# A change to a kernel

A Trainium2 kernel in Tile. Each change is traced through the code before it is run; then its result is given, and at the end why.

## The inputs

From the reference program:

~~~python
D_MODEL = 2048
BATCH = 1
SEQ = 256
DEPTH = 2
HEAD_DIM = 64
MIX_WIDTH = D_MODEL
RW_WIDTH = MIX_WIDTH // 2
AT_WIDTH = MIX_WIDTH - RW_WIDTH
RW_HEADS = RW_WIDTH // HEAD_DIM
AT_HEADS = AT_WIDTH // HEAD_DIM
GQA_GROUP = 4
AT_KV_HEADS = AT_HEADS // GQA_GROUP
KV_WIDTH = AT_KV_HEADS * HEAD_DIM
DECAY_RANK = max(32, int(round(1.8 * D_MODEL ** 0.5 / 32)) * 32)
ICLR_RANK = DECAY_RANK
WINDOW = 128
BLOCK = 128
ROPE_THETA = 10000.0
NORM_EPS = 1e-6
LNX_EPS = 64e-5
RW_SHIFT_WIDTH = 3 * RW_WIDTH + DECAY_RANK + ICLR_RANK
IN_COLS = RW_SHIFT_WIDTH + RW_WIDTH + AT_WIDTH + 2 * KV_WIDTH + AT_WIDTH
kernel_name = "hybrid_rwkv7_swa_sink_encoder"
_drawn_inputs = setup_inputs
def setup_inputs(seed: int = 0) -> dict:
    key = jax.random.key(seed)
    ks = jax.random.split(key, 18)
    f32 = jnp.float32
    nrm = lambda k, shape, s: jax.random.normal(k, shape, f32) * s
    x = nrm(ks[0], (BATCH, SEQ, D_MODEL), 1.0)
    positions = (jnp.arange(SEQ, dtype=jnp.int32)[None, :]
                 + jax.random.randint(ks[1], (BATCH, 1), 0, 1024, dtype=jnp.int32))
    norm_g = 1.0 + nrm(ks[2], (DEPTH, D_MODEL), 0.02)
    w_in = nrm(ks[3], (DEPTH, D_MODEL, IN_COLS), D_MODEL ** -0.5)
    shift_mu = jax.random.uniform(ks[4], (DEPTH, 2, RW_SHIFT_WIDTH), f32, 0.0, 0.5)
    profile = jnp.tile(-6.5 + 5.0 * jnp.linspace(0.0, 1.0, HEAD_DIM, dtype=f32) ** 0.85, RW_HEADS)
    w0 = profile + nrm(ks[5], (DEPTH, 2, RW_WIDTH), 0.1)
    decay_up = nrm(ks[6], (DEPTH, 2, DECAY_RANK, RW_WIDTH), 0.5 * DECAY_RANK ** -0.5)
    a0 = nrm(ks[7], (DEPTH, 2, RW_WIDTH), 0.1)
    iclr_up = nrm(ks[8], (DEPTH, 2, ICLR_RANK, RW_WIDTH), 0.5 * ICLR_RANK ** -0.5)
    k_k = 0.85 + nrm(ks[9], (DEPTH, RW_WIDTH), 0.02)
    k_a = 1.0 + nrm(ks[10], (DEPTH, RW_WIDTH), 0.02)
    r_k = nrm(ks[11], (DEPTH, RW_HEADS, HEAD_DIM), 0.1)
    lnx_g = 1.0 + nrm(ks[12], (DEPTH, RW_WIDTH), 0.02)
    lnx_b = nrm(ks[13], (DEPTH, RW_WIDTH), 0.02)
    sink = nrm(ks[14], (DEPTH, AT_HEADS), 0.5)
    w_out = nrm(ks[15], (DEPTH, MIX_WIDTH, D_MODEL), MIX_WIDTH ** -0.5)
    final_g = 1.0 + nrm(ks[16], (D_MODEL,), 0.02)
    return {"x": x, "positions": positions, "norm_g": norm_g, "w_in": w_in, "shift_mu": shift_mu,
            "w0": w0, "decay_up": decay_up, "a0": a0, "iclr_up": iclr_up, "k_k": k_k, "k_a": k_a,
            "r_k": r_k, "lnx_g": lnx_g, "lnx_b": lnx_b, "sink": sink, "w_out": w_out,
            "final_g": final_g}
def setup_inputs(seed=0):
    import zlib
    import numpy as np
    out = dict(_drawn_inputs(seed))
    spreads = {}
    factors = {'decay_up': 4.253,
     'k_k': 5.065,
     'k_a': 4.067,
     'lnx_g': 4.904,
     'lnx_b': 4.629,
     'sink': 8.0,
     'final_g': 2.905}
    for name, (base, spread) in spreads.items():
        noise = np.random.default_rng([zlib.crc32(name.encode()), seed]).standard_normal(out[name].shape)
        drawn = base * np.exp(spread * noise) if base else spread * noise
        out[name] = jnp.asarray(drawn.astype(out[name].dtype))
    for name, factor in factors.items():
        out[name] = (out[name] * factor).astype(out[name].dtype)
    return out
~~~

## The kernel

This version passes the check below. Parts that the changes do not touch are left out, as marked.

~~~python
from contextlib import ExitStack
import numpy as np
import concourse.bass as bass
import concourse.tile as tile
from concourse import mybir
from concourse._compat import with_exitstack
F32 = mybir.dt.float32
F32R = mybir.dt.float32r
F16 = mybir.dt.float16
BF16 = mybir.dt.bfloat16
U8 = mybir.dt.uint8
I32 = mybir.dt.int32
AF = mybir.ActivationFunctionType
ALU = mybir.AluOpType
AX = mybir.AxisListType
PSUM = bass.MemoryType.PSUM
D = 2048
T = 256
DEPTH = 2
RW = 1024
NKT = D // 128
NP = 8
RANK = 96
NORM_EPS = 1e-6
LNX_EPS = 64e-5
CHUNK = 64
NC = T // CHUNK
DECAY_C = -0.5 * float(np.exp(-0.5))
NEG = -1e30
P_NG, P_MU0, P_MU1, P_KK, P_KA, P_RK, P_LG, P_LB, P_A0 = 0, 16, 42, 68, 76, 84, 92, 100, 108
P_N = 124
NSH = 26
QG0 = 2 + 4 * 8 + 2
GROUPS = 32
STAGE_B = [0, 4, 6, 8, 10, 12, 14, 16, 18, 20, 21, 24, 30, 31]
STAGE_I = [0, 1, 4, 6, 8, 10, 12, 14, 16, 18, 20, 21, 24, 26, 28, 28]
STAGE_P = [9, 9, 10, 23, 26, 26, 27, 31]
ATT = [
    [3, 4, 10, 12, 15, 16, 20, 24, 28, 31],
    [0, 2, 3, 6, 8, 10, 12, 16, 18, 19, 20, 24, 24, 28],
    [0, 1, 13, 13, 16, 16, 17, 20, 21, 23, 24, 27, 31, 31, 31],
]
PRIO_B = 95
PREFETCH = 2
def _layout():
    names = ["ident", "ones", "bones", "cen", "gmf", "gmb"]
    off = {n: 128 * i for i, n in enumerate(names)}
    n = 128 * len(names)
    off["inv"] = n
    off["sgn"] = n + 1
# ... lines 51 to 55 left out
    off["eye"] = n
    return off, n + 64
MAGIC = 12582912.0
PI_IN = 3.1415925
def split_const(v, bits, n):
    parts = []
    rest = float(v)
    for i in range(n):
        q = 2.0 ** (int(np.floor(np.log2(abs(rest)))) - bits + 1)
        p = np.round(rest / q) * q if i < n - 1 else float(np.float32(rest))
        parts.append(float(p))
        rest -= p
    return parts
LEVELS = [1, 2, 4, 8, 16, 32]
C_OFF, C_N = _layout()
C_KEEP = C_OFF["band"]
def make_consts():
    c = np.zeros((128, C_N), np.float32)
    r = np.arange(128)
    blk = (r[:, None] // 64 == r[None, :] // 64).astype(np.float32)
    put = lambda n, v: c.__setitem__((slice(None), slice(C_OFF[n], C_OFF[n] + v.shape[1])), v)
    put("ident", np.eye(128, dtype=np.float32))
    put("ones", np.ones((128, 128), np.float32))
    put("bones", blk)
    put("cen", np.eye(128, dtype=np.float32) - blk / 64.0)
    jj, tt = (r % 64)[:, None], np.arange(64)[None, :]
    put("gmf", np.concatenate([jj < tt, jj <= tt], 1).astype(np.float32))
    put("gmb", np.concatenate([jj > tt, jj >= tt], 1).astype(np.float32))
    band = np.zeros((128, 2, 256), np.float32)
    i, k = r[:, None], r[None, :]
    band[:, 0, 128:] = np.where(k <= i, 0.0, NEG)
    band[:, 1, :128] = np.where(k >= i, 0.0, NEG)
# ... lines 88 to 95 left out
    for li, b in enumerate(LEVELS):
        lo = cols[(cols // b) % 2 == 0]
        up = cols[(cols // b) % 2 == 1]
        m[:, li, 0] = row[:, None] // b == lo[None, :] // b + 1
        m[:, li, 1] = row[:, None] // b == up[None, :] // b - 1
    put("lvl", m.reshape(128, -1))
    put("eye", (row[:, None] == cols[None, :]).astype(np.float32))
    return c
@with_exitstack
def hybrid_trunk_kernel(ctx, tc, xT, wi, wv, wo, par, fing, dup, iup, sink, pos, cst, out):
    nc = tc.nc
    V, A, G, PE, SY = nc.vector, nc.scalar, nc.gpsimd, nc.tensor, nc.sync
    def pool(name, bufs, **kw):
        return ctx.enter_context(tc.tile_pool(name=name, bufs=bufs, **kw))
    ctx.enter_context(tc.manual_schedule(engines={mybir.EngineType.PE}))
    cp = pool("cp", 1)
    wrp = pool("wrp", 3)
    wsp = pool("wsp", 2)
    sp = pool("sp", 1)
    big = pool("big", 4)
    dram = pool("dram", 1, space=bass.MemoryType.DRAM)
    ps_main = pool("ps_main", 2, space=PSUM)
    ps_c = pool("ps_c", 1, space=PSUM)
    ps_w = pool("ps_w", 4, space=PSUM)
    def wbank(name):
        return ps_w.tile([128, 512], F32, tag="w", name=name)
    def st(tag, shape, dt=F32, bufs=1):
        return sp.tile([128, *shape], dt, tag=tag, name=tag, bufs=bufs)
    def pick(t, rows, off, *dims):
        a = t[rows]
        return bass.AP(tensor=a.tensor, offset=a.offset + off, ap=[a.ap[0], *dims])
    every = slice(0, 128)
    half = (slice(0, 64), slice(64, 128))
    NL = len(LEVELS)
    PR = cp.tile([128, DEPTH, P_N], F32, name="PR")
    C = cp.tile([128, C_KEEP], F32, name="C")
    cc = lambda n, w=128: C[:, C_OFF[n] : C_OFF[n] + w]
    ident, ones, bones, cen = (cc(n) for n in ("ident", "ones", "bones", "cen"))
    gm = (cc("gmf"), cc("gmb"))
    def bigt(dt, name):
        return big.tile([128, NKT, T], dt, tag="big", name=name)
    def x_split(XH, XL, x, k, l):
        g = G0[:, k : k + 1] if l == 0 else PR[:, l, P_NG + k : P_NG + k + 1]
        A.activation(XH[:, k, :], x, AF.Copy, scale=g)
        V.scalar_tensor_tensor(XL[:, k, :], x, g, XH[:, k, :].bitcast(F32), op0=ALU.mult, op1=ALU.subtract)
    class Norm:
        def add(self, sums):
            pr = wbank("pr")
            self.rt = rt = st("rt", [2])
            self.dg = st("dg", [2, 128])
            for b in range(2):
                for i, a in enumerate(sums):
                    PE.matmul(pr[:, b : b + 1], a[:, b * 128 : (b + 1) * 128], ones[:, 0:1], start=(i == 0), stop=(i == len(sums) - 1))
            with tc.high_priority(offset=100):
                V.tensor_scalar(rt, pr[:, 0:2], 1.0 / D, NORM_EPS, op0=ALU.mult, op1=ALU.add)
                G.tensor_tensor(rt, rt, mhalf[:, 0:2], op=ALU.pow)
                for b in range(2):
                    V.tensor_scalar(self.dg[:, b, :], ident, rt[:, b : b + 1], None, op0=ALU.mult)
        def spread(self):
            pb = self.pb = wbank("pb")
            for b in range(2):
                PE.matmul(pb[:, b * 128 : (b + 1) * 128], ones, self.dg[:, b, :], start=True, stop=True)
            self.rb = st("rb", [T])
            A.activation(self.rb, pb[:, 0:T], AF.Copy)
    def wload(src):
        raw = wrp.tile([128, 1024], F32, tag="raw", name="raw")
        SY.dma_start(out=raw, in_=src)
        return raw
    def wsplit(raw):
        hi = wsp.tile([128, 1024], F32R, tag="hi", name="hi")
        lo = wsp.tile([128, 1024], F32R, tag="lo", name="lo")
        for i in range(2):
            q = slice(i * 512, (i + 1) * 512)
            A.activation(hi[:, q], raw[:, q], AF.Copy)
            V.tensor_tensor(lo[:, q], raw[:, q], hi[:, q].bitcast(F32), op=ALU.subtract)
        return hi, lo
    def halves(src, first=None):
        return [lambda: wsplit(first if first is not None else wload(src[0])), lambda: wsplit(wload(src[1]))]
    class Stream:
        def __init__(self):
            self.q = []
            self.ready = []
            self.timers = []
        def add(self, load, steps, done=None):
            self.q.append((load, steps, done))
        def later(self, n, fn):
            self.timers.append([n, fn])
        def run(self, n):
            for _ in range(n):
                load, steps, done = self.q[0]
                if not self.ready:
                    self.ready.append(load())
                if len(self.ready) == 1 and len(steps) <= PREFETCH and len(self.q) > 1:
                    self.ready.append(self.q[1][0]())
                steps.pop(0)(self.ready[0])
                if not steps:
                    self.q.pop(0)
                    self.ready.pop(0)
                    if done:
                        done()
                for t in self.timers:
                    t[0] -= 1
                due = [t for t in self.timers if t[0] <= 0]
                self.timers = [t for t in self.timers if t[0] > 0]
                for t in due:
                    t[1]()
    S = Stream()
    def gemm(src, operands, evac, first=None, begin=None):
        box = []
        def step(kk):
            def f(w):
                if not box:
                    box.append(ps_main.tile([128, T], F32, tag="m", name="pm"))
                    if begin:
                        begin()
                pm = box[0]
                rh, rl = operands()
                k = kk % 8
                wh, wl = w[0][:, k * 128 : (k + 1) * 128], w[1][:, k * 128 : (k + 1) * 128]
                PE.matmul(pm, wh, rh[:, kk, :], start=(kk == 0), stop=False)
                PE.matmul(pm, wh, rl[:, kk, :], start=False, stop=False)
                PE.matmul(pm, wl, rh[:, kk, :], start=False, stop=(kk == 15))
            return f
        ld = halves(src, first)
        S.add(ld[0], [step(k) for k in range(8)])
        S.add(ld[1], [step(k) for k in range(8, 16)], lambda: evac(box[0]))
    first_w = wrp.tile([128, 1024], F32, tag="raw", name="raw")
    G0 = cp.tile([128, NKT], F32, name="G0")
    X0 = bigt(F32, "X0")
    SY.dma_start(out=first_w[:, 0:512], in_=wi[0, 0, 0, :, 0:512])
    SY.dma_start(out=G0, in_=par[0, :, P_NG : P_NG + NKT])
    for a, b in ((0, 2), (2, 4), (4, 8), (8, 12), (12, 16)):
        SY.dma_start(out=X0[:, a:b, :], in_=xT[:, a:b, :])
        if a == 0:
            SY.dma_start(out=first_w[:, 512:1024], in_=wi[0, 0, 0, :, 512:1024])
    mhalf = cp.tile([128, 4], F32, name="mhalf")
    V.memset(mhalf, -0.5)
    DP = cp.tile([128, DEPTH, NSH + 8 + 8 + 16], F32, name="DP")
    LV = cp.tile([128, NL, 2, 128], U8, name="LV")
    AB, AL, VB, QB = (cp.tile([128, 2, NC, 128], F16, name=n) for n in ("AB", "AL", "VB", "QB"))
    MSK = cp.tile([128, NC, 64], F16, name="MSK")
    EYE = cp.tile([128, 64], F16, name="EYE")
    band = cp.tile([128, 512], BF16, name="band")
    FG = cp.tile([128, NKT], F32, name="FG")
    SK = cp.tile([128, DEPTH * 16], F32, name="SK")
    COS = cp.tile([128, T], F32, name="COS")
    SIN = cp.tile([128, T], F32, name="SIN")
    def setup():
        posi = st("t1", [T], I32, bufs=3)
        SY.dma_start(out=posi, in_=pos.to_broadcast([128, T]))
        SY.dma_start(out=FG, in_=fing)
        SY.dma_start(out=SK, in_=sink.to_broadcast([128, DEPTH * 16]))
        cin = st("mv", [C_N - C_KEEP], bufs=3)
        SY.dma_start(out=cin, in_=cst[:, C_KEEP:C_N])
        for l in range(DEPTH):
            s = DP[:, l, 0:NSH]
            V.tensor_tensor(s, PR[:, l, P_MU0 : P_MU0 + NSH], PR[:, l, P_MU1 : P_MU1 + NSH], op=ALU.add)
            V.tensor_scalar(s, s, -1.0, 1.0, op0=ALU.mult, op1=ALU.add)
            h = DP[:, l, NSH : NSH + 8]
            V.tensor_scalar(h, PR[:, l, P_KA : P_KA + 8], 0.5, None, op0=ALU.mult)
            V.tensor_scalar(DP[:, l, NSH + 8 : NSH + 16], h, -1.0, 1.0, op0=ALU.mult, op1=ALU.add)
            V.tensor_scalar(DP[:, l, NSH + 16 : NSH + 32], PR[:, l, P_A0 : P_A0 + 16], 0.5, None, op0=ALU.mult)
        V.tensor_scalar(SK, SK, 8.0, None, op0=ALU.mult)
        yield
        ang = st("g", [T], bufs=2)
        nn = st("g", [T], bufs=2)
        V.tensor_copy(ang, posi)
        V.tensor_scalar(ang, ang, C[:, C_OFF["inv"] : C_OFF["inv"] + 1], None, op0=ALU.mult)
        def reduce_by(dst, src, period, bits, shift):
            V.tensor_scalar(nn, src, 1.0 / period, shift, op0=ALU.mult, op1=ALU.add)
            V.tensor_scalar(nn, nn, MAGIC, MAGIC, op0=ALU.add, op1=ALU.subtract)
            cur = src
            for p in split_const(period, bits, 4):
                V.scalar_tensor_tensor(dst, nn, -p, cur, op0=ALU.mult, op1=ALU.add)
                cur = dst
        two_pi = 2.0 * np.pi
        reduce_by(ang, ang, two_pi * 4096.0, 7, 0.0)
        for dst, shift, add in ((SIN, 0.0, 0.0), (COS, 0.25, np.pi / 2)):
            reduce_by(dst, ang, two_pi, 11, shift)
            if add:
                V.tensor_scalar(dst, dst, float(add), None, op0=ALU.add)
            V.tensor_scalar(dst, dst, PI_IN, -PI_IN, op0=ALU.min, op1=ALU.max)
            A.activation(dst, dst, AF.Sin)
        V.tensor_scalar(SIN, SIN, C[:, C_OFF["sgn"] : C_OFF["sgn"] + 1], None, op0=ALU.mult)
        yield
        V.tensor_copy(
            LV.rearrange("p l s (n x) -> p (l s) n x", x=32),
            cin[:, 512 : 512 + 64 * NL].rearrange("p (n x) -> p n x", x=32).unsqueeze(2).to_broadcast([128, 2 * NL, NC, 32]),
        )
        for m in (AL, VB, QB):
            V.memset(m, 0.0)
        V.memset(MSK, 1.0)
        V.memset(MSK[:, :, 0:1], 0.0)
        V.tensor_copy(band, cin[:, 0:512])
        V.tensor_copy(EYE, cin[:, 512 + 64 * NL : 576 + 64 * NL])
        yield
    def window(n, *gens, groups=GROUPS):
        done = 0
        for i in range(groups):
            for g, at in gens:
                for _ in range(at.count(i)):
                    if g.__name__ == "scan_b":
                        with tc.high_priority(offset=PRIO_B):
                            next(g, None)
                    else:
                        next(g, None)
            upto = n * (i + 1) // groups
            S.run(upto - done)
            done = upto
    class Layer:
        pass
    layers = []
    for l in range(DEPTH):
        L = Layer()
        L.xin = layers[-1].xd if layers else xT
        if l + 1 < DEPTH:
            L.xd = dram.tile([128, NKT, T], F32, tag=f"xd{l}", name=f"xd{l}")
        layers.append(L)
    end = Layer()
    def queue_inputs(l):
        L = layers[l]
        prm = lambda o, j: PR[:, l, o + j : o + j + 1]
        dpm = lambda o, j: DP[:, l, o + j : o + j + 1]
        def inproj(ct, evac, **kw):
            gemm(wi[l, ct], lambda: (L.XH, L.XL), evac, **kw)
        def shift_evac(j, place):
            def evac(pm):
                dst = place()
                u = st("u", [T], bufs=2)
                V.tensor_tensor(u, pm, L.norm.rb, op=ALU.mult)
                A.activation(dst, u, AF.Identity, scale=dpm(0, j))
                V.scalar_tensor_tensor(dst[:, 1:T], u[:, 0 : T - 1], prm(P_MU0, j), dst[:, 1:T], op0=ALU.mult, op1=ALU.add)
                V.scalar_tensor_tensor(dst[:, 0 : T - 1], u[:, 1:T], prm(P_MU1, j), dst[:, 0 : T - 1], op0=ALU.mult, op1=ALU.add)
            return evac
        def silu_evac(place):
            def evac(pm):
                g = st("g", [T], bufs=2)
                th = st("g", [T], bufs=2)
                V.tensor_tensor(g, pm, L.norm.rb, op=ALU.mult)
                A.activation(th, g, AF.Tanh, scale=0.5)
                V.scalar_tensor_tensor(place(), th, 1.0, g, op0=ALU.add, op1=ALU.mult)
            return evac
        def new(t, name, tag, bufs):
            def place():
                t[name] = st(tag, [T], bufs=bufs)
                return t[name]
            return place
        def xw_evac(pm):
            t = {}
            shift_evac(24, new(t, "xw", "kr", 4))(pm)
            xw = t["xw"]
            A.activation(xw[0:RANK, :], xw[0:RANK, :], AF.Tanh)
            V.memset(xw[RANK : RANK + 1, :], 1.0)
            L.TW = (st("TW", [T], F32R), st("acc", [T], F32R))
            split(L.TW, xw, RANK + 1)
        def xa_evac(pm):
            t = {}
            shift_evac(25, new(t, "xa", "kr", 4))(pm)
            L.XA = (st("XA", [T], F32R), st("rrot", [T], F32R))
            split(L.XA, t["xa"], RANK)
        def split(hl, x, rows):
            hi, lo = (a[0:rows] for a in hl)
            A.activation(hi, x[0:rows], AF.Copy)
            V.tensor_tensor(lo, x[0:rows], hi.bitcast(F32), op=ALU.subtract)
        if l == 0:
            inproj(0, lambda pm: S.later(16, lambda: xw_evac(pm)), first=first_w)
        else:
            inproj(0, xw_evac)
        inproj(1, xa_evac)
        L.ts = [dict() for _ in range(NP)]
        def ups(p, t):
            def begin():
                for n, src, rows in (("iu", iup, RANK), ("du", dup, RANK + 1)):
                    t[n] = st("g", [2, 128], bufs=2)
                    SY.dma_start(out=t[n][0:rows], in_=src[l, :, :, p * 128 : (p + 1) * 128].rearrange("d r c -> r d c"))
            return begin
        def value_evac(p, t):
            ev = shift_evac(8 + p, new(t, "v", "vg", 8))
            def evac(pm):
                ev(pm)
                for n, rows in (("iu", RANK), ("du", RANK + 1)):
                    raw = t[n]
                    t[n] = (st(n + "h", [2, 128], F32R), st(n, [2, 128], F32R))
                    split(t[n], raw, rows)
            return evac
        for p, t in enumerate(L.ts):
            inproj(2 + 4 * p, shift_evac(p, new(t, "k", "kr", 4)), begin=ups(p, t))
            inproj(3 + 4 * p, value_evac(p, t))
            inproj(4 + 4 * p, shift_evac(16 + p, new(t, "r", "kr", 4)))
            inproj(5 + 4 * p, silu_evac(new(t, "gr", "vg", 8)))
        rope = []
        def rope_evac(place):
            def evac(pm):
                if not rope:
                    rope.extend((st("TW", [T]), st("XA", [T])))
                    V.tensor_tensor(rope[0], COS, L.norm.rb, op=ALU.mult)
                    V.tensor_tensor(rope[1], SIN, L.norm.rb, op=ALU.mult)
                CR, SR = rope
                raw = st("u", [T], bufs=2)
                rot = st("rrot", [T])
                A.activation(raw, pm, AF.Copy)
                for q in range(4):
                    SY.dma_start(out=rot[q * 32 : q * 32 + 32, :], in_=raw[(q ^ 1) * 32 : (q ^ 1) * 32 + 32, :])
                V.tensor_tensor(raw, raw, CR, op=ALU.mult)
                V.tensor_tensor(rot, rot, SR, op=ALU.mult)
                V.tensor_tensor(raw, raw, rot, op=ALU.add)
                hi, lo = place()
                A.activation(hi, raw, AF.Copy)
                V.tensor_tensor(lo, raw, hi.bitcast(F32), op=ALU.subtract)
            return evac
        pvs = []
        def v_step(kk, b):
            def f(w):
                if not pvs:
                    pvs.extend(ps_main.tile([128, T], F32, tag="m", name="pva") for _ in range(2))
                k = kk % 4
                wh, wl = (x[:, k * 256 : (k + 1) * 256] for x in w)
                tb = slice(b * 128, (b + 1) * 128)
                PE.matmul(pvs[b], L.XH[:, kk, tb], wh, start=(kk == 0), stop=False)
                PE.matmul(pvs[b], L.XH[:, kk, tb], wl, start=False, stop=False)
                PE.matmul(pvs[b], L.XL[:, kk, tb], wh, start=False, stop=(kk == 15))
            return f
        def v_evac():
            L.VA = st("VA", [2, 256])
            for b in range(2):
                V.tensor_scalar(L.VA[:, b, :], pvs[b], L.norm.rt[:, b : b + 1], None, op0=ALU.mult)
        for qt in range(4):
            S.add(
                lambda qt=qt: wsplit(wload(wv[l, qt])),
                [v_step(qt * 4 + k, b) for k in range(4) for b in range(2)],
                v_evac if qt == 3 else None,
            )
        def k_place(m):
            def place():
                if m == 0:
                    L.KA = [st("KA", [2, T], F32R), [st(n, [T], F32R) for n in ("kd", "kkr")]]
                return L.KA[0][:, m, :], L.KA[1][m]
            return place
        for m in range(2):
            inproj(2 + 4 * NP + m, rope_evac(k_place(m)))
        L.tq = [dict() for _ in range(8)]
        def q_place(j):
            def place():
                hi = st("kr", [T], F32R, bufs=4)
                lo = st(("iu", "du", "iuh", "duh")[j % 4], [T], F32R)
                L.tq[j]["q"] = (hi, lo)
                return hi, lo
            return place
        for n in ("q0", "q1", "q2", "q3", "g0", "q4", "g1", "q5", "g2", "q6", "g3", "q7", "g4", "g5", "g6", "g7"):
            j = int(n[1])
            if n[0] == "q":
                inproj(QG0 + 2 * j, rope_evac(q_place(j)))
            else:
                inproj(QG0 + 2 * j + 1, silu_evac(new(L.tq[j], "g", "vg", 8)))
    def queue_output(l):
        L = layers[l]
        last = l + 1 == DEPTH
        def tile_of(k):
            xs = []
            def begin():
                xs.append(st("vg", [T], bufs=8))
                SY.dma_start(out=xs[0], in_=L.xin[:, k, :])
            def evac(pm):
                if last and k == 0:
                    L.X2 = bigt(F32, "X2")
                x = L.X2[:, k, :] if last else xs[0]
                V.tensor_tensor(x, pm, xs[0], op=ALU.add)
                to = end if last else layers[l + 1]
                if k == 0:
                    to.norm = Norm()
                    to.acc = st("acc", [T])
                    if not last:
                        to.XH, to.XL = bigt(F32R, "XH"), bigt(F32R, "XL")
                if not last:
                    x_split(to.XH, to.XL, x, k, l + 1)
                    SY.dma_start(out=L.xd[:, k, :], in_=x)
                if k == 0:
                    A.activation(to.acc, x, AF.Square)
                else:
                    sq = st("mf", [T])
                    A.activation(sq, x, AF.Square)
                    if k < NKT - 1:
                        V.tensor_tensor(to.acc, to.acc, sq, op=ALU.add)
                    else:
                        to.sums = [to.acc, sq]
                if last:
                    A.activation(x, x, AF.Identity, scale=FG[:, k : k + 1])
                elif k == NKT - 1:
                    S.later(7, lambda: to.norm.add(to.sums))
                    S.later(14, lambda: to.norm.spread())
            return evac, begin
        for k in range(NKT):
            ev, be = tile_of(k)
            gemm(wo[l, k], lambda: (L.MH, L.ML), ev, begin=be)
    def layer(l):
        L = layers[l]
        prm = lambda o, j: PR[:, l, o + j : o + j + 1]
        dpm = lambda o, j: DP[:, l, o + j : o + j + 1]
        L.MH, L.ML = MH, ML = bigt(F32R, "MH"), bigt(F32R, "ML")
        def mix_split(j, y, g2):
            mf = st("mf", [T])
            V.scalar_tensor_tensor(mf, y, 0.5, g2, op0=ALU.mult, op1=ALU.mult)
            A.activation(MH[:, j, :], mf, AF.Copy)
            V.tensor_tensor(ML[:, j, :], mf, MH[:, j, :].bitcast(F32), op=ALU.subtract)
        order = (list(range(NC)), list(range(NC - 1, -1, -1)))
        cs = lambda c: slice(c * 64, (c + 1) * 64)
        def low_rank(o, w, x):
            PE.matmul(o, w[0], x[0], start=True, stop=False)
            PE.matmul(o, w[0], x[1], start=False, stop=False)
            PE.matmul(o, w[1], x[0], start=False, stop=True)
        def scan_p(p, t):
            K, VV, R, iu, du = t["k"], t["v"], t["r"], t["iu"], t["du"]
            dd = lambda x: x.rearrange("p (d x) -> p d x", d=2)
            two = lambda x: x.unsqueeze(1).to_broadcast([128, 2, T])
            c8 = lambda x: x.rearrange("p (n j) -> p n j", j=64)
            pz = wbank("pz")
            for d in range(2):
                low_rank(pz[:, d * T : (d + 1) * T], [a[0 : RANK + 1, d, :] for a in du], [a[0 : RANK + 1] for a in L.TW])
            LW = st("lw", [2 * T])
            A.activation(LW, pz, AF.Tanh, scale=0.5)
            pa = wbank("pa")
            for d in range(2):
                low_rank(pa[:, d * T : (d + 1) * T], [a[0:RANK, d, :] for a in iu], [a[0:RANK] for a in L.XA])
            TH = st("th", [2 * T])
            for d in range(2):
                A.activation(TH[:, d * T : (d + 1) * T], pa[:, d * T : (d + 1) * T], AF.Tanh, scale=0.5, bias=dpm(NSH + 16, d * 8 + p))
            sq = st("t1", [T], bufs=3)
            A.activation(sq, K, AF.Square, scale=prm(P_KK, p))
            KR = st("kkr", [T])
            A.activation(KR, K, AF.Identity, scale=prm(P_KK, p))
            yield
            pk = wbank("pk")
            PE.matmul(pk[:, 0:T], bones, sq, start=True, stop=True)
            V.tensor_scalar(LW, LW, 1.0, None, op0=ALU.add)
            msk = MSK.rearrange("p c j -> p (c j)")
            for x in (LW[:, 0:T], LW[:, T : 2 * T][:, ::-1]):
                V.tensor_tensor_scan(x, msk, x, 0.0, op0=ALU.mult, op1=ALU.add)
            PP = st("pp", [2, NC, 64])
            IP = st("ip", [2, NC, 64])
            A.activation(PP.rearrange("p d c j -> p (d c j)"), LW, AF.Exp, scale=DECAY_C)
            A.activation(IP.rearrange("p d c j -> p (d c j)"), LW, AF.Exp, scale=-DECAY_C)
            KD = st("kd", [T])
            V.reciprocal(KD, pk[:, 0:T])
            V.scalar_tensor_tensor(KD, KD, 1e24, KR, op0=ALU.min, op1=ALU.mult)
            yield
            MV = st("mv", [2, NC, 2, 64], bufs=3)
            BK = st("bk", [2, NC, 3, 64])
# ... lines 543 to 562 left out
            PC = st("pc", [2, NC], bufs=3)
# ... lines 564 to 575 left out
        def scan_i(p, t):
            VV, BK, MV = t["v"], t["BK"], t["MV"]
            GE = [st(f"ge{h}", [2, NC, 2, 64], bufs=2) for h in range(2)]
# ... lines 579 to 596 left out
            BT = st("bt", [2, 2, 3, 64], bufs=2)
# ... lines 598 to 612 left out
            TC = st("tv", [2, NC * 64], F16)
# ... lines 614 to 620 left out
            for li, b in enumerate(LEVELS):
# ... lines 622 to 634 left out
                QC = st("qc", [2, 128], F16)
# ... lines 636 to 661 left out
            FN = st("q16", [2, NC * 64], F16)
# ... lines 663 to 668 left out
            VF = st("vf", [2, NC * 64])
# ... lines 670 to 680 left out
            SUV = st("suv", [2, NC, 2, 64])
# ... lines 682 to 692 left out
        def scan_b(p, t):
            GE, MV, VF, BT, SUV, PC, bv = (t[n] for n in ("GE", "MV", "VF", "BT", "SUV", "PC", "bv"))
            py = ps_c.tile([128, NC, 64], F32, tag="y", name="py")
            A.activation(py, MSK, AF.Copy, scale=0.0)
            for i in range(NC):
                ci = [order[d][i] for d in range(2)]
                pc = ps_c.tile([128, 3, 2, 64], F32, tag="c", name="pcc")
# ... lines 700 to 703 left out
                RH = st("rh", [2, 64], bufs=2)
# ... lines 705 to 748 left out
        def scans(w):
            gens = []
            for lag, scan, at in ((3, scan_b, STAGE_B), (2, scan_i, STAGE_I), (1, scan_p, STAGE_P)):
                if 0 <= w - lag < NP:
                    gens.append((scan(w - lag, L.ts[w - lag]), at))
            return gens
        def scores(j):
# ... lines 756 to 758 left out
            for h in range(2):
# ... lines 760 to 781 left out
                for q in range(2):
                    V.tensor_scalar(Sc[:, h, q, 0:256], Sc[:, h, q, 0:256], den[:, q : q + 1], None, op0=ALU.mult)
                yield
        def values(j):
            m, g = divmod(j, 4)
            t = L.tq[j]
            PT = []
            for h in range(2):
                ppt = wbank("ppt")
                for kb in range(2):
                    for q in range(2):
                        PE.transpose(ppt[:, kb * 256 + q * 128 : kb * 256 + (q + 1) * 128], t["S"][:, h, q, kb * 128 : (kb + 1) * 128], ident)
                PT.append(st("ip" if h else "pp", [2, 256]))
                A.activation(PT[h].rearrange("p a b -> p (a b)"), ppt, AF.Copy)
                yield
            po = wbank("po")[:, 0:T]
            for h in range(2):
                kv = 2 * m + h
                for kb in range(2):
                    PE.matmul(po[half[h], :], L.VA[:, kb, kv * 64 : (kv + 1) * 64], PT[h][:, kb, :], start=(kb == 0), stop=(kb == 1))
            mix_split(8 + j, po, t["g"])
            yield
        def attend():
            yield from scores(0)
            for j in range(8):
                s, v = scores(j + 1) if j < 7 else iter(()), values(j)
                for _ in range(2):
                    for g in (s, v):
                        if next(g, g) is not g:
                            yield
                next(v)
                yield
        for w in range(NP + 2):
            window(64, *scans(w), *([(setup_, [4, 10])] if l == 0 and w == 0 else []))
        att = attend()
        window(64, *scans(NP + 2), (att, ATT[0]))
        window(64, (att, ATT[1]))
        window(64, (att, ATT[2]))
        for _ in att:
            pass
    queue_inputs(0)
    V.memset(AB, 0.0)
    L0 = layers[0]
    L0.norm = Norm()
    L0.XH, L0.XL = bigt(F32R, "XH"), bigt(F32R, "XL")
    for k in range(NKT):
        x_split(L0.XH, L0.XL, X0[:, k, :], k, 0)
        S.run(1)
        if k == 8:
            SY.dma_start(out=C, in_=cst[:, 0:C_KEEP])
            SY.dma_start(out=PR, in_=par.rearrange("l p n -> p l n"))
    ACC = st("mv", [4 * T], bufs=3)
    for q in range(4):
        x4 = X0[:, 4 * q : 4 * q + 4, :].rearrange("p k t -> p (k t)")
        if q == 0:
            A.activation(ACC, x4, AF.Square)
        else:
            SQ = st("mv", [4 * T], bufs=3)
            A.activation(SQ, x4, AF.Square)
            V.tensor_tensor(ACC, ACC, SQ, op=ALU.add)
    setup_ = setup()
    next(setup_)
    S.later(10, lambda: L0.norm.add([ACC[:, i * T : (i + 1) * T] for i in range(4)]))
    S.later(14, lambda: L0.norm.spread())
    S.run(16)
    for l in range(DEPTH):
        queue_output(l)
        if l + 1 < DEPTH:
            queue_inputs(l + 1)
        layer(l)
        S.run(NKT * 16)
        if l + 1 < DEPTH:
            S.run(32)
    end.norm.add(end.sums)
    end.norm.spread()
    X2 = layers[-1].X2
    for a, b in ((0, 2), (2, 4), (4, 8), (8, 12), (12, 16)):
        x = X2[:, a:b, :]
        V.tensor_tensor(x, x, end.norm.rb.unsqueeze(1).to_broadcast([128, b - a, T]), op=ALU.mult)
        SY.dma_start(out=out[:, a:b, :], in_=x)
_KV_HEADS = 4
def _arrays(x, positions, norm_g, w_in, shift_mu, w0, decay_up, a0, iclr_up, k_k, k_a, r_k, lnx_g, lnx_b, sink, w_out, final_g):
    f = lambda a: np.asarray(a)
    x, w_in, w_out, shift_mu = f(x), f(w_in), f(w_out), f(shift_mu)
    L = w_in.shape[0]
    SH = 3 * RW + 2 * RANK
# ... lines 868 to 873 left out
    for m in range(2):
        for g in range(4):
            at_cols.append(np.concatenate([(8 * m + g) * 64 + np.arange(64), (8 * m + 4 + g) * 64 + np.arange(64)]))
    def tile_of(w, cols):
        t = np.zeros((L, D, 128), w.dtype)
        t[:, :, : len(cols)] = w[:, :, cols]
        return t.reshape(L, 2, 8, 128, 128).transpose(0, 1, 3, 2, 4).reshape(L, 2, 128, 1024)
    tiles = [3 * RW + np.arange(RANK), 3 * RW + RANK + np.arange(RANK)]
    for p in range(NP):
        tiles += [RW + p * 128 + tok, 2 * RW + p * 128 + tok, p * 128 + tok, SH + p * 128 + tok]
    tiles += [k0 + tok, k0 + 128 + tok]
    for j in range(8):
        tiles += [q0 + at_cols[j], g0 + at_cols[j]]
    wi = np.stack([tile_of(w_in, c) for c in tiles], 1)
    wv = w_in[:, :, v0 : v0 + 256].reshape(L, 4, 4, 128, 256).transpose(0, 1, 3, 2, 4).reshape(L, 4, 128, 1024)
    rows = np.concatenate([np.arange(RW)] + [RW + c for c in at_cols])
    wop = w_out[:, rows, :]
    wo = np.stack([tile_of(wop, k * 128 + tok) for k in range(NKT)], 1)
    par = np.zeros((L, 128, P_N), np.float32)
    col = lambda a, n: f(a).reshape(L, n, 128).transpose(0, 2, 1)
# ... lines 894 to 919 left out
def kernel(**inputs):
    import concourse.bacc as bacc
    from concourse.bass_utils import run_bass_kernel_spmd
    arrays = {n: np.ascontiguousarray(a) for n, a in _arrays(**inputs).items()}
    nc = bacc.Bacc("TRN2", target_bir_lowering=False, num_devices=1)
    args = [nc.dram_tensor(n, a.shape, mybir.dt.from_np(a.dtype), kind="ExternalInput").ap() for n, a in arrays.items()]
    out = nc.dram_tensor("out", (128, NKT, T), F32, kind="ExternalOutput").ap()
    with tile.TileContext(nc) as tc:
        hybrid_trunk_kernel(tc, *args, out)
    r = run_bass_kernel_spmd(nc, [arrays], core_ids=[0])
    o = np.asarray(r.results[0]["out"])
    return np.ascontiguousarray(o.transpose(1, 0, 2).reshape(D, T).T).reshape(1, T, D)
~~~

## The check

Each version is built for the chip and then run in the instruction-level simulator with its race detector on. The run must end, and the outputs must be finite and agree with the reference within bounds. A version can fail by a data race, a semaphore race, a deadlock, NaN or inf, wrong values, a read of memory that it has not written, or a refusal by the build. The simulator fills memory that was never written with NaN and refuses most reads of bytes that still belong to an earlier tile. Tile gives a tile its slot at its first write; tiles of one tag take their slots in the order in which the code first writes them, while other ready work may be reordered; a deadlock over slots is found when the kernel is built.

## Change 1, to the kernel above

~~~diff
--- before.py
+++ after.py
@@ -37,8 +37,8 @@
 STAGE_P = [9, 9, 10, 23, 26, 26, 27, 31]
 ATT = [
     [3, 4, 10, 12, 15, 16, 20, 24, 28, 31],
-    [0, 2, 3, 6, 8, 10, 12, 16, 18, 19, 20, 24, 24, 28],
-    [0, 1, 13, 13, 16, 16, 17, 20, 21, 23, 24, 27, 31, 31, 31],
+    [2, 3, 4, 6, 10, 12, 14, 18, 20, 21, 22, 26, 26, 30],
+    [2, 3, 13, 13, 16, 18, 18, 20, 21, 23, 26, 27, 31, 31, 31],
 ]
 PRIO_B = 95
 PREFETCH = 2
@@ -112,7 +112,7 @@
     wrp = pool("wrp", 3)
     wsp = pool("wsp", 2)
     sp = pool("sp", 1)
-    big = pool("big", 4)
+    big = pool("big", 2)
     dram = pool("dram", 1, space=bass.MemoryType.DRAM)
     ps_main = pool("ps_main", 2, space=PSUM)
     ps_c = pool("ps_c", 1, space=PSUM)
@@ -132,12 +132,14 @@
     cc = lambda n, w=128: C[:, C_OFF[n] : C_OFF[n] + w]
     ident, ones, bones, cen = (cc(n) for n in ("ident", "ones", "bones", "cen"))
     gm = (cc("gmf"), cc("gmb"))
-    def bigt(dt, name):
-        return big.tile([128, NKT, T], dt, tag="big", name=name)
-    def x_split(XH, XL, x, k, l):
+    def bigt(dt, name, parts=2):
+        if parts == 1:
+            return big.tile([128, NKT, T], dt, tag="big", name=name)
+        return big.tile([128, NKT, 2, T], dt, tag="big", name=name)
+    def x_split(X, x, k, l):
         g = G0[:, k : k + 1] if l == 0 else PR[:, l, P_NG + k : P_NG + k + 1]
-        A.activation(XH[:, k, :], x, AF.Copy, scale=g)
-        V.scalar_tensor_tensor(XL[:, k, :], x, g, XH[:, k, :].bitcast(F32), op0=ALU.mult, op1=ALU.subtract)
+        A.activation(X[:, k, 0, :], x, AF.Copy, scale=g)
+        V.scalar_tensor_tensor(X[:, k, 1, :], x, g, X[:, k, 0, :].bitcast(F32), op0=ALU.mult, op1=ALU.subtract)
     class Norm:
         def add(self, sums):
             pr = wbank("pr")
@@ -162,13 +164,10 @@
         SY.dma_start(out=raw, in_=src)
         return raw
     def wsplit(raw):
-        hi = wsp.tile([128, 1024], F32R, tag="hi", name="hi")
-        lo = wsp.tile([128, 1024], F32R, tag="lo", name="lo")
-        for i in range(2):
-            q = slice(i * 512, (i + 1) * 512)
-            A.activation(hi[:, q], raw[:, q], AF.Copy)
-            V.tensor_tensor(lo[:, q], raw[:, q], hi[:, q].bitcast(F32), op=ALU.subtract)
-        return hi, lo
+        w = [wsp.tile([128, 1024], F32R, tag=n, name=n) for n in ("hi", "lo")]
+        A.activation(w[0], raw, AF.Copy)
+        V.tensor_tensor(w[1], raw, w[0].bitcast(F32), op=ALU.subtract)
+        return w
     def halves(src, first=None):
         return [lambda: wsplit(first if first is not None else wload(src[0])), lambda: wsplit(wload(src[1]))]
     class Stream:
@@ -200,28 +199,43 @@
                 for t in due:
                     t[1]()
     S = Stream()
-    def gemm(src, operands, evac, first=None, begin=None):
+    PASSES = [[(0, 0), (0, 1)], [(0, 2)], [(0, 3), (0, 4)], [(0, 5)], [(0, 6), (0, 7)], [(1, 0), (1, 1), (1, 2)], [(1, 3), (1, 4), (1, 5)], [(1, 6), (1, 7)]]
+    def gemm(src, operand, evac, first=None, begin=None, fold=True):
         box = []
-        def step(kk):
+        def step(i):
             def f(w):
                 if not box:
-                    box.append(ps_main.tile([128, T], F32, tag="m", name="pm"))
+                    box.append(ps_main.tile([128, 2 * T], F32, tag="m", name="pm"))
                     if begin:
                         begin()
                 pm = box[0]
-                rh, rl = operands()
-                k = kk % 8
-                wh, wl = w[0][:, k * 128 : (k + 1) * 128], w[1][:, k * 128 : (k + 1) * 128]
-                PE.matmul(pm, wh, rh[:, kk, :], start=(kk == 0), stop=False)
-                PE.matmul(pm, wh, rl[:, kk, :], start=False, stop=False)
-                PE.matmul(pm, wl, rh[:, kk, :], start=False, stop=(kk == 15))
+                x = operand()
+                for low, k in PASSES[i % 8]:
+                    kk = i // 8 * 8 + k
+                    wk = w[low][:, k * 128 : (k + 1) * 128]
+                    if low:
+                        PE.matmul(pm[:, 0:T], wk, x[:, kk, 0, :], start=False, stop=(kk == 15))
+                    else:
+                        PE.matmul(pm, wk, x[:, kk].rearrange("p s t -> p (s t)"), start=(kk == 0), stop=(kk == 15))
             return f
+        def done():
+            pm = box[0]
+            if not fold:
+                evac(pm)
+                return
+            cr = st("u", [T], F32R, bufs=2)
+            A.activation(cr, pm[:, T : 2 * T], AF.Copy)
+            def end():
+                PE.matmul(pm[:, 0:T], identr, cr, start=False, stop=True, skip_group_check=True)
+                evac(pm[:, 0:T])
+            S.later(3, end)
         ld = halves(src, first)
         S.add(ld[0], [step(k) for k in range(8)])
-        S.add(ld[1], [step(k) for k in range(8, 16)], lambda: evac(box[0]))
+        S.add(ld[1], [step(k) for k in range(8, 16)], done)
     first_w = wrp.tile([128, 1024], F32, tag="raw", name="raw")
     G0 = cp.tile([128, NKT], F32, name="G0")
-    X0 = bigt(F32, "X0")
+    X0 = bigt(F32, "X0", 1)
+    identr = cp.tile([128, 128], F32R, name="identr")
     SY.dma_start(out=first_w[:, 0:512], in_=wi[0, 0, 0, :, 0:512])
     SY.dma_start(out=G0, in_=par[0, :, P_NG : P_NG + NKT])
     for a, b in ((0, 2), (2, 4), (4, 8), (8, 12), (12, 16)):
@@ -317,7 +331,7 @@
         prm = lambda o, j: PR[:, l, o + j : o + j + 1]
         dpm = lambda o, j: DP[:, l, o + j : o + j + 1]
         def inproj(ct, evac, **kw):
-            gemm(wi[l, ct], lambda: (L.XH, L.XL), evac, **kw)
+            gemm(wi[l, ct], lambda: L.X, evac, **kw)
         def shift_evac(j, place):
             def evac(pm):
                 dst = place()
@@ -410,10 +424,10 @@
                     pvs.extend(ps_main.tile([128, T], F32, tag="m", name="pva") for _ in range(2))
                 k = kk % 4
                 wh, wl = (x[:, k * 256 : (k + 1) * 256] for x in w)
-                tb = slice(b * 128, (b + 1) * 128)
-                PE.matmul(pvs[b], L.XH[:, kk, tb], wh, start=(kk == 0), stop=False)
-                PE.matmul(pvs[b], L.XH[:, kk, tb], wl, start=False, stop=False)
-                PE.matmul(pvs[b], L.XL[:, kk, tb], wh, start=False, stop=(kk == 15))
+                xh, xl = (L.X[:, kk, s, b * 128 : (b + 1) * 128] for s in range(2))
+                PE.matmul(pvs[b], xh, wh, start=(kk == 0), stop=False)
+                PE.matmul(pvs[b], xh, wl, start=False, stop=False)
+                PE.matmul(pvs[b], xl, wh, start=False, stop=(kk == 15))
             return f
         def v_evac():
             L.VA = st("VA", [2, 256])
@@ -457,17 +471,18 @@
                 SY.dma_start(out=xs[0], in_=L.xin[:, k, :])
             def evac(pm):
                 if last and k == 0:
-                    L.X2 = bigt(F32, "X2")
+                    L.X2 = bigt(F32, "X2", 1)
                 x = L.X2[:, k, :] if last else xs[0]
-                V.tensor_tensor(x, pm, xs[0], op=ALU.add)
+                V.tensor_tensor(xs[0], pm[:, T : 2 * T], xs[0], op=ALU.add)
+                V.tensor_tensor(x, pm[:, 0:T], xs[0], op=ALU.add)
                 to = end if last else layers[l + 1]
                 if k == 0:
                     to.norm = Norm()
                     to.acc = st("acc", [T])
                     if not last:
-                        to.XH, to.XL = bigt(F32R, "XH"), bigt(F32R, "XL")
+                        to.X = bigt(F32R, "X")
                 if not last:
-                    x_split(to.XH, to.XL, x, k, l + 1)
+                    x_split(to.X, x, k, l + 1)
                     SY.dma_start(out=L.xd[:, k, :], in_=x)
                 if k == 0:
                     A.activation(to.acc, x, AF.Square)
@@ -486,17 +501,17 @@
             return evac, begin
         for k in range(NKT):
             ev, be = tile_of(k)
-            gemm(wo[l, k], lambda: (L.MH, L.ML), ev, begin=be)
+            gemm(wo[l, k], lambda: L.M, ev, begin=be, fold=False)
     def layer(l):
         L = layers[l]
         prm = lambda o, j: PR[:, l, o + j : o + j + 1]
         dpm = lambda o, j: DP[:, l, o + j : o + j + 1]
-        L.MH, L.ML = MH, ML = bigt(F32R, "MH"), bigt(F32R, "ML")
+        L.M = M = bigt(F32R, "M")
         def mix_split(j, y, g2):
             mf = st("mf", [T])
             V.scalar_tensor_tensor(mf, y, 0.5, g2, op0=ALU.mult, op1=ALU.mult)
-            A.activation(MH[:, j, :], mf, AF.Copy)
-            V.tensor_tensor(ML[:, j, :], mf, MH[:, j, :].bitcast(F32), op=ALU.subtract)
+            A.activation(M[:, j, 0, :], mf, AF.Copy)
+            V.tensor_tensor(M[:, j, 1, :], mf, M[:, j, 0, :].bitcast(F32), op=ALU.subtract)
         order = (list(range(NC)), list(range(NC - 1, -1, -1)))
         cs = lambda c: slice(c * 64, (c + 1) * 64)
         def low_rank(o, w, x):
@@ -817,15 +832,16 @@
         window(64, *scans(NP + 2), (att, ATT[0]))
         window(64, (att, ATT[1]))
         window(64, (att, ATT[2]))
+        S.run(4)
         for _ in att:
             pass
     queue_inputs(0)
     V.memset(AB, 0.0)
     L0 = layers[0]
     L0.norm = Norm()
-    L0.XH, L0.XL = bigt(F32R, "XH"), bigt(F32R, "XL")
+    L0.X = bigt(F32R, "X")
     for k in range(NKT):
-        x_split(L0.XH, L0.XL, X0[:, k, :], k, 0)
+        x_split(L0.X, X0[:, k, :], k, 0)
         S.run(1)
         if k == 8:
             SY.dma_start(out=C, in_=cst[:, 0:C_KEEP])
@@ -839,6 +855,7 @@
             SQ = st("mv", [4 * T], bufs=3)
             A.activation(SQ, x4, AF.Square)
             V.tensor_tensor(ACC, ACC, SQ, op=ALU.add)
+    A.activation(identr, ident, AF.Copy)
     setup_ = setup()
     next(setup_)
     S.later(10, lambda: L0.norm.add([ACC[:, i * T : (i + 1) * T] for i in range(4)]))
@@ -849,7 +866,7 @@
         if l + 1 < DEPTH:
             queue_inputs(l + 1)
         layer(l)
-        S.run(NKT * 16)
+        S.run(NKT * 16 - 4)
         if l + 1 < DEPTH:
             S.run(32)
     end.norm.add(end.sums)
~~~

### Trace

1. Hunks, in order.
- `ATT`: rows 2 and 3 move later inside their windows.
- `big`: from 4 to 2 slots; `bigt` tiles become `[128, NKT, 2, T]` (32 KiB per partition) or, with `parts == 1`, 16 KiB.
- `x_split`: writes hi and lo halves of one tile `X`.
- `wsplit`: one op per 1024 columns, tags `hi`/`lo`.
- `PASSES`, `gemm`: `pm` grows to `[128, 2*T]` in `ps_main` (2 slots, tag `m`); `done` copies the upper half to `cr` (tag `u`, 2 slots), then `S.later(3, end)` issues a fold matmul and the evacuation.
- `identr`: new constant tile, 512 B; written by `A.activation(identr, ident, AF.Copy)`.
- `inproj`, `v_step`, `queue_output`, `mix_split`: operands renamed to `L.X`, `L.M`; outputs use `fold=False`.
- `S.run(4)` after the windows, and `S.run(NKT * 16 - 4)`.

2. Space. `big` was 4 × 16 KiB = 64 KiB and is now 2 × 32 KiB = 64 KiB. `identr` adds 512 B; the total cannot be formed from the printed lines. PSUM: `ps_main` 2 banks, `ps_c` tags `y` and `c` 2, `ps_w` 4, so 8 banks. `pm` has 512 fp32, which is 2 KiB, the one-bank limit for a matmul in the Trainium skill's PSUM page.

3. `big` lifetimes. X0 takes slot 0, X slot 1. M of layer 0 needs slot 0: X0's last reads are `x_split` and the four `AF.Square`, all before `layer(0)`. Layer 1's `to.X` is first written by output tile 0's evacuation, after every layer 0 input step has been issued, so X's slot can be released. M of layer 1 follows the old M, and X2 follows X. The two-slot rotation holds.

4. Values of the split GEMM. Entries 0 to 4 of `PASSES` cover hi weights k = 0..7, entries 5 to 7 cover lo weights k = 0..7; eight steps per half, as before. The wide product gives wh·xh in columns 0:T and wh·xl in T:2T; the low one adds wl·xh to 0:T. `start=(kk == 0)` clears the whole bank once, in the first step. The wide kk = 15 carries `stop=True` before low kk = 8..15 run with `start=False`. By the same skill page the stop flag has no effect on hardware, so the sums stand. Whether a group check objects is not shown by the printed lines.

5. The fold's operands. `identr` is F32R and `cr` is F32R in SBUF, output in PSUM. C is loaded at `k == 8`; `identr` is written before `S.run(16)`. GEMM 0 ends at `k == 15`, so its fold is emitted in that `S.run(16)`, after the write. That closes a read of an unwritten `identr`.

6. When does `end` fire? In `Stream.run`, `done()` is called before `for t in self.timers: t[0] -= 1`. So the timer is 3, becomes 2 in the very step that ends the GEMM, 1 after the next step, and 0 after the second next step. There the step's function has already been called by `steps.pop(0)(self.ready[0])`. Thus the fold is emitted after the matmuls of the second following step.

7. Ordinary GEMM after GEMM. GEMM n sits in slot A, n+1 starts in slot B. Two steps into n+1 the fold of n is emitted; n+2 needs slot A sixteen steps after the end of n. No conflict. GEMM 0 of layer 0 differs: its `evac` adds `S.later(16, ...)`, so `xw_evac` comes at step 18, while GEMM 2 first writes at step 17. Its slot waits for the Vector read of `pm`, which needs only `rb` (spread emitted at step 14) and a `u` slot. The `u` order is cr0, cr1, then xw's u; cr0 is free after the fold at step 2. No later PE work is needed, so the wait ends.

8. The other user of tag `m`: `v_step`. The queue order is `inproj(5 + 4 * p, ...)` for p = 7, that is ct 33, then the four `S.add` of V steps. `pvs.extend(ps_main.tile([128, T], F32, tag="m", name="pva") for _ in range(2))` makes two tiles, and the list is `for k in range(4) for b in range(2)`. Step 1 first writes `pvs[0]`; step 2 first writes `pvs[1]`.

9. Slots there, by hand. Suppose ct 33 holds slot A; ct 32, in slot B, was folded and evacuated during ct 33. At the end of ct 33 its timer is 2. V step 1: `pvs[0]` takes B; timer 1. V step 2: `PE.matmul(pvs[1], ...)` needs slot A; only afterwards does the timer reach 0 and emit `PE.matmul(pm[:, 0:T], identr, cr, ...)` and `evac`. Can slot A be free before? Its release depends on all accessors of `pm`, among them this fold and the `silu_evac` read after it.

10. Can PE issue the fold earlier? `ctx.enter_context(tc.manual_schedule(engines={mybir.EngineType.PE}))` puts PE under manual scheduling, so its instructions stand in code order: `pvs[1]` matmul first, fold second. The first waits for slot A, slot A waits for the fold, and the fold stands behind it on PE. B cannot serve, as `pvs[0]` accumulates until kk = 15. The cycle closes on every run, in layer 0 already. In the earlier kernel `evac(box[0])` was emitted in ct 33's last step, needing no PE work afterwards.

11. Remaining places. After V, `v_evac` is emitted at once and frees both slots in order. `S.run(4)` emits g7's fold and only output entries 0 to 3, k = 0..4, which are scan columns of M; the 4 is deducted later. For outputs, `xs[0]` takes `pm[:, T : 2 * T]` and then `x` takes the sum with `pm[:, 0:T]`, each with one PSUM input. Scan bodies are partly left out and are not needed here.

12. Weighing. The slot cycle between the second V accumulator and the fold of ct 33 is certain if PE keeps code order, and the build finds it before any value is computed. The stop flag before the low passes is a lesser doubt. The forecast is a deadlock over the `ps_main` slots, reported while building.

Verdict before the run: it deadlocks (chance of passing: 10 in 100).

### Result

The version deadlocked.

~~~text
DeadlockException: Deadlock detected!
Tile py_2170 (needed by I-2171, InstActivation from kernel.py::711) is waiting for a slot of tag 'y' of pool 'ps_c' (bufs=1); all of that tag's slots are held by py_1448.
Tile iuh_744 (needed by I-746, InstActivation from kernel.py::372) is waiting for a slot of tag 'iuh' (without tag= or offset=, a tile's tag is its name) of pool 'sp' (bufs=1); all of that tag's slots are held by iuh_473.
Tile tv_1519 (needed by I-1520, InstTensorCopy from kernel.py::629) is waiting for a slot of tag 'tv' (without tag= or offset=, a tile's tag is its name) of pool 'sp' (bufs=1); all of that tag's slots are held by tv_926.
Tile TW_5640 (needed by I-5642, InstTensorTensor from kernel.py::405) is waiting for a slot of tag 'TW' (without tag= or offset=, a tile's tag is its name) of pool 'sp' (bufs=1); all of that tag's slots are held by TW_314.
Tile XA_5641 (needed by I-5643, InstTensorTensor from kernel.py::406) is waiting for a slot of tag 'XA' (without tag= or offset=, a tile's tag is its name) of pool 'sp' (bufs=1); all of that tag's slots are held by XA_325.
Tile duh_748 (needed by I-750, InstActivation from kernel.py::372) is waiting for a slot of tag 'duh' (without tag= or offset=, a tile's tag is its name) of pool 'sp' (bufs=1); all of that tag's slots are held by duh_477.
Tile g_587 (needed by I-589, InstTensorTensor from kernel.py::348) is waiting for a slot of tag 'g' (without tag= or offset=, a tile's tag is its name) of pool 'sp' (bufs=2); all of that tag's slots are held by g_579, g_581.
Tile pm_636 (needed by I-637, InstMatmult from kernel.py::219) is waiting for a slot of tag 'm' of pool 'ps_main' (bufs=2); all of that tag's slots are held by pm_524, pm_578.
Tile hi_722 (needed by I-724, InstActivation from kernel.py::168) is waiting for a slot of tag 'hi' (without tag= or offset=, a tile's tag is its name) of pool 'wsp' (bufs=2); all of that tag's slots are held by hi_625, hi_700.
[cut]
~~~

## Why change 1 failed

Another version passed the same check. Against the failing version (the hunks that bear on the fault; 2 others are left out):

~~~diff
--- before.py
+++ after.py
@@ -393,8 +393,8 @@
                     split(t[n], raw, rows)
             return evac
         for p, t in enumerate(L.ts):
-            inproj(2 + 4 * p, shift_evac(p, new(t, "k", "kr", 4)), begin=ups(p, t))
-            inproj(3 + 4 * p, value_evac(p, t))
+            inproj(2 + 4 * p, shift_evac(p, new(t, "k", "kr", 4)))
+            inproj(3 + 4 * p, value_evac(p, t), begin=lambda p=p, t=t: S.later(4, ups(p, t)))
             inproj(4 + 4 * p, shift_evac(16 + p, new(t, "r", "kr", 4)))
             inproj(5 + 4 * p, silu_evac(new(t, "gr", "vg", 8)))
         rope = []
@@ -421,18 +421,19 @@
         def v_step(kk, b):
             def f(w):
                 if not pvs:
-                    pvs.extend(ps_main.tile([128, T], F32, tag="m", name="pva") for _ in range(2))
+                    pvs.append(ps_main.tile([128, 2 * T], F32, tag="m", name="pva"))
                 k = kk % 4
                 wh, wl = (x[:, k * 256 : (k + 1) * 256] for x in w)
                 xh, xl = (L.X[:, kk, s, b * 128 : (b + 1) * 128] for s in range(2))
-                PE.matmul(pvs[b], xh, wh, start=(kk == 0), stop=False)
-                PE.matmul(pvs[b], xh, wl, start=False, stop=False)
-                PE.matmul(pvs[b], xl, wh, start=False, stop=(kk == 15))
+                o = pvs[0][:, b * 256 : (b + 1) * 256]
+                PE.matmul(o, xh, wh, start=(kk == 0 and b == 0), stop=False, skip_group_check=True)
+                PE.matmul(o, xh, wl, start=False, stop=False, skip_group_check=True)
+                PE.matmul(o, xl, wh, start=False, stop=(kk == 15 and b == 1), skip_group_check=True)
             return f
         def v_evac():
             L.VA = st("VA", [2, 256])
             for b in range(2):
-                V.tensor_scalar(L.VA[:, b, :], pvs[b], L.norm.rt[:, b : b + 1], None, op0=ALU.mult)
+                V.tensor_scalar(L.VA[:, b, :], pvs[0][:, b * 256 : (b + 1) * 256], L.norm.rt[:, b : b + 1], None, op0=ALU.mult)
         for qt in range(4):
             S.add(
                 lambda qt=qt: wsplit(wload(wv[l, qt])),
@@ -840,10 +841,14 @@
     L0 = layers[0]
     L0.norm = Norm()
     L0.X = bigt(F32R, "X")
-    for k in range(NKT):
-        x_split(L0.X, X0[:, k, :], k, 0)
+    have = 0
+    for i in range(16):
+        need = i // 8 * 8 + 1 + max(k for p in PASSES[: i % 8 + 1] for _, k in p)
+        for k in range(have, need):
+            x_split(L0.X, X0[:, k, :], k, 0)
+        have = need
         S.run(1)
-        if k == 8:
+        if i == 8:
             SY.dma_start(out=C, in_=cst[:, 0:C_KEEP])
             SY.dma_start(out=PR, in_=par.rearrange("l p n -> p l n"))
     ACC = st("mv", [4 * T], bufs=3)
~~~

The reported cycle runs between tag `g` (two slots) and tag `m` (two slots). `S.later(3, end)` moves each folded evacuation past the first two steps of the next GEMM. When a pair's last GEMM (`silu_evac`) is followed by the next pair's first, `begin=ups(p, t)` runs in step 1. It writes `iu` and `du` with `st("g", [2, 128], bufs=2)`, and only after step 2 does `silu_evac` ask for its own `g`.

In the message, `g_579` and `g_581`, numbered right after `pm_578`, are that `iu` and `du`, and `g_587`, first written at line 348, is the `silu_evac` tile of `pm_524`. The raw tiles are freed by `split` in `value_evac`, after the v GEMM. That GEMM's `pm_636` needs a slot held by `pm_524` and `pm_578`; `pm_524` cannot leave until `g_587` exists. The rule, first writes of one tag in code order, comes from the stated Tile behaviour, and the message shows the holders. The other waiting tiles are likely downstream.

In the kernel before the change `evac(box[0])` ran in the GEMM's own last step, so its `g` tiles came before the next `begin`.

The first hunk shown cures it: `begin=lambda p=p, t=t: S.later(4, ups(p, t))` on the v GEMM puts the loads after the previous pair's `silu_evac`.

On a chip. The build stops while the instructions are being ordered, so no program exists and nothing reaches a chip.

The trace in hindsight. The forecast outcome was right, but by a different cycle from the reported one. Steps 9 and 10 follow `pvs[1]` behind the fold of ct 33; by the code that cycle is real too (not run, absent from the printed part), and the single accumulator of the second hunk shown removes it.

Step 7 is false: "No conflict." The next pair's `begin` takes both `g` slots in step 1, before `silu_evac` after step 2. Step 11 is false: "entries 0 to 3, k = 0..4"; `PASSES` entries 0 to 3 reach k = 5, still scan columns.

A third fault was missed: with one `x_split` per `S.run(1)`, entry 0 reads k = 1 before it is written (not run). The third hunk shown removes it. The stop-flag doubt stays unsettled.

To carry over. When an evacuation is deferred past the start of the next GEMM, list every tag that the next GEMM's `begin` and first steps write, and check that none of those slots is needed by the deferred evacuation before it can be released.
